# A change to a kernel

A Trainium2 kernel in raw Bass. Each change is traced through the code before it is run; then its result is given, and at the end why.

## The inputs

From the reference program:

~~~python
D_MODEL = 1024
BATCH = 1
SEQ = 1024
DEPTH = 1
DEC_BATCH = 8
DEC_SEQ = 1
PAST_LEN = 256
PAGE_SIZE = 128
N_HEADS = 8
HEAD_DIM = 64
V_DIM = 2 * HEAD_DIM
QK_WIDTH = N_HEADS * 2 * HEAD_DIM
ATTN_WIDTH = N_HEADS * V_DIM
ROPE_THETA = 10000.0
Q_BLOCK = 128
POOL_WINDOWS = (2, 4, 8, 16)
POOL_GROUPS = len(POOL_WINDOWS)
POOL_GROUP_DIM = 128
POOL_WIDTH = POOL_GROUPS * POOL_GROUP_DIM
POOL_OUT_DIM = D_MODEL // POOL_GROUPS
POOL_BUF = max(POOL_WINDOWS) - 1
N_BRANCHES = 2
IN_COLS = 2 * QK_WIDTH + ATTN_WIDTH + POOL_WIDTH + N_BRANCHES * D_MODEL
N_GROUPS = 4
EXPERTS_PER_GROUP = 4
N_EXPERTS = N_GROUPS * EXPERTS_PER_GROUP
TOP_K_IN_GROUP = 2
EXPERT_FF = D_MODEL // 4
LN_EPS = 1e-5
SUBLN_EPS = 1e-5
N_MOD = 6
kernel_name = "hybrid_pool_diffattn_hmoe_decode_step"
~~~

The reference program's inputs, by name, type and shape:

~~~text
x_prompt: float32 [1, 1024, 1024]
x_sample: float32 [8, 1, 1024]
cache_k: float32 [1, 20, 128, 8, 2, 64]
cache_v: float32 [1, 20, 128, 8, 128]
state_pool: float32 [1, 8, 15, 512]
page_table: int32 [8, 2]
c_prompt: float32 [1, 1024]
c_sample: float32 [8, 1024]
w_ada: float32 [1, 1024, 6144]
b_ada: float32 [1, 6144]
w_in: float32 [1, 1024, 5632]
lambda_q1: float32 [1, 64]
lambda_k1: float32 [1, 64]
lambda_q2: float32 [1, 64]
lambda_k2: float32 [1, 64]
subln_g: float32 [1, 128]
w_pool: float32 [1, 4, 128, 256]
pool_scale: float32 [1, 1024]
w_out: float32 [1, 1024, 1024]
ln1_g: float32 [1, 1024]
ln1_b: float32 [1, 1024]
w_group: float32 [1, 1024, 4]
b_group: float32 [1, 4]
w_router: float32 [1, 1024, 16]
b_router: float32 [1, 16]
w_e_gate: float32 [1, 16, 1024, 256]
w_e_up: float32 [1, 16, 1024, 256]
w_e_down: float32 [1, 16, 256, 1024]
ln2_g: float32 [1, 1024]
ln2_b: float32 [1, 1024]
~~~

## The kernel

This version passes the check below. Parts that the changes do not touch are left out, as marked.

~~~python
from contextlib import ExitStack
import numpy as np
import concourse.bass as bass
from concourse import mybir
F32 = mybir.dt.float32
F32R = mybir.dt.float32r
BF16 = mybir.dt.bfloat16
I32 = mybir.dt.int32
U32 = mybir.dt.uint32
ALU = mybir.AluOpType
ACT = mybir.ActivationFunctionType
AX = mybir.AxisListType
P = 128
D = 1024
KC = D // P
SEQ = 1024
NS = 8
T = SEQ + NS
PIECE = T // 3
NT = SEQ // P
H = 8
# ... lines 22 to 36 left out
SLOT_TILES = (2 * T + NE * (P - 1)) // P
# ... lines 38 to 43 left out
for _n, _w in (("ident", 128), ("mask", 128), ("tri", 128), ("half", 2), ("lane", 8), ("delta", 64), ("coef_a", 1), ("coef_b", 1),
               ("corr", 64), ("sel", 8), ("tok", 9), ("start", SLOT_TILES), ("valid", 9), ("dec", 4), ("eps", 1), ("ones", 128), ("row", 128)):
# ... lines 46 to 49 left out
def constants():
# ... lines 51 to 68 left out
    valid = np.ones((P, NT + 1))
# ... lines 70 to 72 left out
    put("eps", EPS)
    put("ones", 1.0)
# ... lines 75 to 81 left out
    def __init__(self, sem, per, first=0):
        self.sem, self.per, self.first = sem, per, first
    def wait(self, eng, h, k):
        eng.wait_ge(self.sem, h * self.per + (self.first + k + 1))
    def wait_first(self, eng, k):
        eng.wait_ge(self.sem, k + 1)
class Again:
    def __init__(self, sem, last):
        self.sem, self.last = sem, last
    def wait(self, eng, value):
        eng.wait_ge(self.sem, self.last + value)
class Chain:
    def __init__(self, eng, sem):
        self.eng, self.sem, self.base, self.n = eng, sem, 0, 0
# ... lines 96 to 118 left out
def _build(nc, ctx, I, O):
# ... lines 120 to 123 left out
    def dram(name, shape, dt=F32):
        return nc.dram_tensor(name, shape, dt, kind="Internal").ap()
# ... lines 126 to 145 left out
    def const(name):
        a, b = CONST_COLS[name]
        return cst[:, a:b]
    ident, ones = const("ident"), const("ones")
    S = ctx.enter_context(nc.psum_tensor("S", [P, 2048], F32))
    T0 = ctx.enter_context(nc.psum_tensor("T0", [P, 512], F32))
    AB = ctx.enter_context(nc.psum_tensor("AB", [P, 1024], F32))
    OB = ctx.enter_context(nc.psum_tensor("OB", [P, 512], F32))
    TB = [T0, AB[:, 0:512]]
    PB = AB[:, 512:1024]
    Sb = [S[:, 512 * i:512 * i + 512] for i in range(4)]
# ... lines 157 to 170 left out
    ks = smp.take(8)
    sE = smp.take(16, 8, 2)
    sT = smp.take(32, 2, 16)
    wsum = smp.take(16, 2, 8)
    dgw = smp.take(8)
    stat = smp.take(12, 2, 6)
    mv = smp.take(2)
    rstd1 = smp.take(1)
    pt = sb("pt", [1, 16], I32)
    mod_d = dram("mod_d", [9, NMOD * D])
# ... lines 181 to 186 stand in the diff
    x_p = I["x_prompt"].rearrange("b s d -> (b s) d")
    x_s = I["x_sample"].rearrange("b s d -> (b s) d")
    w_in = I["w_in"][0].rearrange("(k p) n -> p k n", p=P)
    w_ada = I["w_ada"][0].rearrange("(k p) n -> p k n", p=P)
    y_p = O[0].rearrange("b s d -> (b s) d")
    y_s = O[1].rearrange("b s d -> (b s) d")
    nk_p = O[2].rearrange("l b (t p) h m d -> (l b) p t h (m d)", p=P)
    nv_p = O[3].rearrange("l b (t p) h d -> (l b) p t h d", p=P)
    nk_s = O[5].rearrange("l b s h m d -> (l s) b h (m d)")
    nv_s = O[6].rearrange("l b s h d -> (l s) b h d")
# ... lines 197 to 207 left out
    cossin = f.take(2 * T, 2, T)
# ... lines 209 to 234 left out
    hT = [r.take(KC * T, KC, T) for _ in range(2)]
# ... lines 236 to 252 left out
    f.take(2 * T)
    ubuf = [f.take(16 + T) for _ in range(2)]
    sA = f.take(16 + SEQ)
    sB = f.take(16 + SEQ)
    pooled = f.take(T)
    poolo = [f.take(T) for _ in range(2)]
# ... lines 259 to 269 left out
    plr = [r1.take(T) for _ in range(2)]
# ... lines 271 to 288 left out
    f.take(2 * T)
# ... lines 290 to 292 left out
    gate0 = [f.take(PIECE) for _ in range(2)]
    gate1 = f.take(T)
    poolc = f.take(T)
    O32 = f.take(T)
    sqr = f.take(T)
# ... lines 298 to 300 left out
    q32, k32, v32 = f.take(T), f.take(T), f.take(T)
    assert f.at - 3 * T >= ada_one + KC * AW // 2 - KC * P
    swp = [f.take(PIECE) for _ in range(2)]
# ... lines 304 to 311 left out
    qb = sqr[:, 0:1024].rearrange("p (b f) -> p b f", b=8)
# ... lines 313 to 318 left out
    def ev(name, per, first=0):
        return Event(sem(name), per, first)
    s_ready, smax, exp_done, comb = ev("s_ready", 8), ev("smax", 8), ev("exp_done", 8), ev("comb", 8)
    t_ready, wt_hi, wt_lo, pv_done = ev("t_ready", 10), ev("wt_hi", 10), ev("wt_lo", 10), ev("pv_done", 10)
    o_copied = ev("o_copied", 4)
    kt_ready, kt_copied = ev("kt_ready", 5), ev("kt_copied", 5)
    qk_hi, qk_lo, v_hi, v_lo = ev("qk_hi", 1), ev("qk_lo", 1), ev("v_hi", 1), ev("v_lo", 1)
    sT_done, sT_ready = ev("sT_done", 1), ev("sT_ready", 1)
    q_st, qb_landed = sem("q_stored"), sem("q_everywhere")
    smx_done, sexp_done, pn_done = ev("smx_done", 1), ev("sexp_done", 1), ev("pn_done", 1)
# ... lines 329 to 335 stand in the diff
    poolc_landed = sem("poolc_landed")
    mg_st = sem("merged_stored")
    kout_st, vout_st, kvs_st = sem("kout_stored"), sem("vout_stored"), sem("kvs_stored")
    def at(a, n=D):
        return F[:, a:a + n]
    mt32 = [at(a).rearrange("p (k n) -> p k n", k=KC) for a in (0, 1024, 2064)]
    x3 = [at(3088), at(4112)]
    y3 = at(5136)
    x1t = [at(6160), at(17128)]
    g1b, l1g, l1b, sc2b, sh2b = at(7872), at(18160), at(16096), at(19192), at(20216)
# ... lines 346 to 358 left out
    lanes_ready, lanes_copied = Again(pnT_ready.sem, H), Again(w8_done.sem, H)
    assert f.at <= NF - 18 * SLOT_TILES - P
    r3 = Pool_(R, NR)
    wo = [r3.take(KC * D, KC, D) for _ in range(2)]
    r3.at = 2 * KC * T
    mhl = [[r3.take(D, KC, P) for _ in range(2)] for _ in range(3)]
    WB = [AB[:, :], S[:, 0:1024], S[:, 1024:2048]]
    off3 = resum[:, 0:1]
    TABLES = 13
    def at3(n):
        t = NT if n == 0 else n - 1
        return t, NS if n == 0 else P
# ... lines 371 to 377 stand in the diff
    m_hi, m_lo = sem("m_hi"), sem("m_lo")
    wout_ready, wout_used = sem("wout_ready"), sem("wout_used")
    var_done, std_done = sem("var_done"), sem("std_done")
    h2_done = sem("h2_done")
    x1_st, h2_st = [sem(f"x1_st{i}") for i in range(2)], [sem(f"h2_st{i}") for i in range(2)]
    h2T_ready, h2T_copied, rl_ready = sem("h2T_ready"), sem("h2T_copied"), sem("rl_ready")
    x1_ready = sem("x1_ready")
    w12 = sb("w12", [P, 18], F32)
    w1c, w2c = w12[:, 0:9], w12[:, 9:18]
    slot = [sb(f"slot{i}", [P, 9], U32) for i in range(2)]
# ... lines 388 to 456 left out
    x5_landed = [Again(ld_c, 48), Again(ld_x, 16 * 9), Again(ld_small, 16 * 8)]
    y5_landed = [Again(s_, 16 * (SLOT_TILES // 2)) for s_ in xg_landed] + [Again(sem(f"y5_landed{i}"), 0) for i in range(2, NT + 1)]
    out_st = Again(stT_ready, 1)
    tab5 = sem("tab5")
    mul5, sum5 = Again(h_full, 16), Again(ld_pool, 16)
    square_done, std5, mean_done, total_done = Again(h_hi, 17), Again(h_lo, 16), Again(xT_done, 16), Again(modT_copied, EARLY)
    out_ready, unit5 = Again(ada_done, NADA), Again(uT_copied, 8)
# ... lines 464 to 473 left out
    def kind(g):
        h, c = chunk_of(g // 3)
        return h, 3 * c + g % 3
    def step_pieces(h, i):
        first = 9 + 15 * h
        if h == H - 1:
            return [first + j for j in ((0,), (1,), (2,), (3,), (4, 5), (), (), ())[i]]
        return [first + j for j in ((0, 1), (2, 3), (4, 5), (6, 7), (8, 9), (10,), (11, 12), (13, 14))[i]]
    PBANK = (PB, TB[1])
    UBANK = (TB[1], TB[1], TB[1], Sb[0])
# ... lines 484 to 490 stand in the diff
        eng.wait_ge(w_hi.sem, U_CHUNKS + s + 1)
        eng.wait_ge(w_lo.sem, U_CHUNKS + s + 1)
    def raw_landed(s):
        return 16 * (U_CHUNKS // 2 + s // 2 + 1)
    def copied(eng, g):
        eng.wait_ge(piece_copied.sem, 3 * U_CHUNKS + g + 1)
    def ready(eng, g):
        eng.wait_ge(piece_ready.sem, 3 * U_CHUNKS + g + 1)
    def block_rows(h, i):
        return Wt[:, (8 * h + i) % 3, :]
# ... lines 501 to 508 left out
    def _(sp):
        with nc.allow_non_contiguous_dma(reason="small tables by feature"):
# ... lines 511 to 515 left out
            def ada(n):
# ... lines 517 to 522 left out
                sp.dma_start(badab[b][0:9, 0:AW], I["b_ada"][:, col:col + AW].to_broadcast([9, AW])).then_inc(ld_ada[b], 16)
# ... lines 524 to 536 left out
            for m, name in enumerate(("lambda_q1", "lambda_k1", "lambda_q2", "lambda_k2")):
                sp.dma_start(lamv[:, m, :], I[name].to_broadcast([P, 64])).then_inc(ld_small, 16)
# ... lines 539 to 573 left out
            def swap(g):
                h, n = kind(g)
                turn = 6 * h + n
                cols = slice((n % 3) * PIECE, (n % 3 + 1) * PIECE)
# ... lines 578 to 589 left out
                kt_copied.wait(sp, h, 1)
                sp.dma_start(nk_p[0, :, :, h:h + 1, :].rearrange("p t a d -> p t (a d)"), kout).then_inc(kout_st, 16)
                kt_copied.wait(sp, h, 4)
                sp.dma_start(nv_p[0, :, :, h:h + 1, :].rearrange("p t a d -> p t (a d)"), vt32).then_inc(vout_st, 16)
                sp.dma_start(nk_s[0, :, h:h + 1, :].rearrange("b a d -> b (a d)"), kso).then_inc(kvs_st, 16)
                sp.dma_start(nv_s[0, :, h:h + 1, :].rearrange("b a d -> b (a d)"), vso).then_inc(kvs_st, 16)
            def merged_stored(h):
                merged.wait(sp, h, 0)
                sp.dma_start(mg_d[h], poolc).then_inc(mg_st, 16)
            def queries_stored(h):
# ... lines 600 to 611 stand in the diff
                if k >= 5:
                    sp.wait_ge(wo_lo, k - 4)
                    sp.wait_ge(wo_hi, k - 4)
                sp.dma_start(wo32[b], wov[:, k, :]).then_inc(wo_landed[b].sem, 16)
            def columns3(n):
                b, (t, rows) = n % 3, at3(n)
                heads = 7 if n < 4 else 8
                if n >= 4:
                    sp.wait_ge(mg_st, 16 * H)
                if n >= 3:
# ... lines 622 to 631 left out
            def first_w_out():
# ... lines 633 to 639 left out
                table(brg[:, 0:4], I["b_group"].to_broadcast([P, 4]))
                table(brg[:, 4:20], I["b_router"].to_broadcast([P, 16]))
# ... lines 642 to 646 left out
            def first_columns():
                columns3(0)
                columns3(1)
                table(g1b, mod_d[0:1, 2 * D:3 * D].to_broadcast([P, D]))
            def last_tables():
# ... lines 652 to 654 left out
                table(l1b, I["ln1_b"].to_broadcast([P, D]))
# ... lines 656 to 662 left out
                for k, dst, src in ((5, l1g, I["ln1_g"]), (6, sc2b, mod_d[0:1, 4 * D:5 * D]), (7, sh2b, mod_d[0:1, 3 * D:4 * D])):
                    sp.wait_ge(wo_hi, k + 1)
                    sp.wait_ge(wo_lo, k + 1)
                    table(dst, src.to_broadcast([P, D]))
# ... lines 667 to 673 left out
            page_of = [sp.value_load(pt[0:1, n:n + 1], min_val=0, max_val=N_PHYS - 1) for n in range(16)]
            sp.wait_ge(ada_done, NADA)
            pages(0, ck, k_landed)
            sp.wait_ge(u_st, 16 * 8)
            for b in range(3):
                sp.wait_ge(ada_st[b], 16 * ABUF[EARLY:].count(b))
            queries_everywhere(0)
            for h in range(H):
                for i in range(8):
                    if i == 1:
# ... lines 684 to 689 stand in the diff
                        merged_stored(h - 1)
                    if i == 5:
                        if h < H - 1:
                            queries_everywhere(h + 1)
                        if h:
                            sp.wait_ge(mg_st, 16 * h)
                        else:
                            for b in range(2):
                                sp.wait_ge(pool_st[b], 16 * 4)
                        sp.dma_start(poolc, pool_d[h]).then_inc(poolc_landed, 16)
# ... lines 700 to 765 left out
            sp.dma_start(g2b, mod_d[0:1, 5 * D:6 * D].to_broadcast([P, D])).then_inc(tab5, 16)
            sp.dma_start(l2g, I["ln2_g"].to_broadcast([P, D])).then_inc(tab5, 16)
            sp.dma_start(l2b, I["ln2_b"].to_broadcast([P, D])).then_inc(tab5, 16)
# ... lines 769 to 786 left out
            for t in range(NT + 1):
                out_ready.wait(sp, t + 1)
                sp.dma_start(y_p[t * P:(t + 1) * P, :] if t < NT else y_s, ya[t][0:P if t < NT else NS, :]).then_inc(out_st.sem, 16)
                if t == 2:
                    sp.dma_start(x5[NT][0:NS, :], x1_d[SEQ:T, :]).then_inc(x5_landed[2].sem, 16)
# ... lines 792 to 794 left out
    def _(pe):
        mm, tr = nc.tensor.matmul, nc.tensor.transpose
        def mm3(out, w, m, start=True, stop=True):
            mm(out, w[0], m[1], start=start, stop=False)
            mm(out, w[1], m[0], start=False, stop=False)
            return mm(out, w[0], m[0], start=False, stop=stop)
        pe.wait_ge(ld_c, 48)
        pe.wait_ge(silu_done, 1)
        for k in range(KC):
            last = tr(TB[0][:, 9 * k:9 * k + 9], crow[0:9, k * P:(k + 1) * P], ident[0:9, 0:9])
        last.then_inc(cT_done, 1)
        pe.wait_ge(cT_copied, 1)
        def ada(n, bank):
            pe.wait_ge(ld_ada[ABUF[n]], 32 * ada_turn(n))
            for k in range(KC):
                for j in range(LANES):
                    last = mm(bank[32 * j:32 * j + 9, 0:LW], sTc[:, k, :], adaw[ABUF[n]][:, k, LW * j:LW * j + LW],
                              start=(k == 0), stop=(k == KC - 1), skip_group_check=True)
# ... lines 813 to 820 left out
        def x_columns(q):
            for m in range(4 * q, 4 * q + 4):
# ... lines 823 to 826 left out
                for t in range(4):
                    last = tr(TB[m % 2][:, t * P:(t + 1) * P], xr[:, 4 * (m % 2) + t, (m // 2) * P:(m // 2 + 1) * P], ident)
                last.then_inc(xT_done, 1)
        for n in range(EARLY):
            if n >= 4:
                pe.wait_ge(ada_row, n - 3)
            ada(n, Sb[n % 4])
# ... lines 834 to 843 left out
        def late(n):
# ... lines 845 to 847 left out
            bank = Sb[2 + n % 2]
            for k in range(KC):
                for j in range(LANES):
                    last = mm(bank[32 * j:32 * j + 9, 0:LW], sTc[:, k, :], adaw[ABUF[n]][:, k, LW * j:LW * j + LW],
                              start=(k == 0), stop=(k == KC - 1), skip_group_check=True)
# ... lines 853 to 856 left out
        def piece(b, s, bank, low):
            x = [t[:, :, s * PIECE:(s + 1) * PIECE] for t in hT]
            for k in range(KC):
                mm(bank[:, 0:PIECE], whl[b][0][:, k, :], x[1][:, k, :], start=(k == 0), stop=False)
                mm(bank[:, 0:PIECE], whl[b][0][:, k, :], x[0][:, k, :], start=False, stop=False)
            low()
            for k in range(KC):
                last = mm(bank[:, 0:PIECE], whl[b][1][:, k, :], x[0][:, k, :], start=False, stop=(k == KC - 1))
            return last
        def state_columns():
            pe.wait_ge(ld_pool, 16)
            for g in range(4):
                last = tr(TB[0][:, 120 * g:120 * g + 120], stt[0:120, g * P:(g + 1) * P], ident[0:120, 0:120])
            last.then_inc(stT_ready, 1)
        def turn_u(g):
# ... lines 872 to 875 left out
            tr(UBANK[g][0:NS, P:2 * P], ubuf[g % 2][:, 16 + SEQ:16 + T], ident).then_inc(uT_ready, 1)
        def pooling(g):
            pe.wait_ge(pool_split, 2 * (g + 1))
            pe.wait_ge(pl_hi, 2 * (g + 1))
            for c in range(2):
                for s in range(3):
# ... lines 882 to 884 left out
                    mm3(POOLBANK[n][:, 0:PIECE], [w[:, c * P:(c + 1) * P] for w in wpr],
                        [x[:, s * PIECE:(s + 1) * PIECE] for x in plr]).then_inc(pool_ready, 1)
        for g in range(4):
            w_hi.wait_first(pe, g)
            for s in range(3):
# ... lines 890 to 892 left out
                piece(g % 2, s, Sb[n % 2], lambda: w_lo.wait_first(pe, g)).then_inc(piece_ready.sem, 1)
# ... lines 894 to 913 left out
        def kv_rows(h, n):
# ... lines 915 to 919 left out
            bank = Sb[1 + 2 * (n % 2)]
# ... lines 921 to 924 left out
            else:
                tr(bank[0:NS, 0:P], k32[:, SEQ:T], ident)
                last = tr(bank[0:NS, P:2 * P], v32[:, SEQ:T], ident)
            last.then_inc(kt_ready.sem, 1)
        def scores(h, i):
            if i:
                exp_done.wait(pe, h, i - 1)
            else:
                qk_hi.wait(pe, h, 0)
                qk_lo.wait(pe, h, 0)
# ... lines 935 to 941 stand in the diff
                for x, y in ((0, 1), (1, 0), (0, 0)):
                    for m in range(2):
                        half = slice(HD * m, HD * m + HD)
                        mm(S[:, m * SEQ + a:m * SEQ + a + n], qhl[x][half, i * P:(i + 1) * P], khl[y][half, a:a + n],
                           start=(x == 0 and y == 1), stop=(x == 0 and y == 0), skip_group_check=True)
            for m in range(2):
                last = mm(S[:, m * SEQ + i * P:m * SEQ + L], identb[:, :], maskb[:, :], start=False, stop=True, skip_group_check=True)
            last.then_inc(s_ready.sem, 1)
        def turn(h, n):
            p, g = group(n)
# ... lines 952 to 958 stand in the diff
            elif n == 3:
                sexp_done.wait(pe, h, 0)
            elif n == 5:
                w8_done.wait(pe, h, 0)
            elif n == 6:
                osT_copied.wait(pe, h, 0)
            else:
                wt_lo.wait(pe, h, n - 1)
            below = ((0, 0), (0, 1), (1, 1)) if g == p else ((0, 0), (0, 1), (1, 0), (1, 1))
            for place, (j, t) in enumerate(below):
                last = tr(TB[0][:, place * P:(place + 1) * P],
                          block_rows(h, 2 * p + t)[:, (2 * g + j) * P:(2 * g + j + 1) * P], ident)
            last.then_inc(t_ready.sem, 1)
        def product(h, n):
            p, g = group(n)
            if n == 0:
                v_lo.wait(pe, h, 0)
                if h:
                    o_copied.wait(pe, h - 1, 3)
            elif g == 0:
                o_copied.wait(pe, h, p - 1)
            wt_lo.wait(pe, h, n)
            for j in range(2):
                skip = P if g == p and j == 1 else 0
                last = mm3(OB[:, skip:256], [v[:, 2 * g + j, :] for v in vhl], [w[:, 256 * j:256 * j + 256 - skip] for w in wt[n % 2]],
                           start=(g == 0 and j == 0), stop=(g == p and j == 1))
            last.then_inc(pv_done.sem, 1)
        def squares(h):
# ... lines 987 to 999 stand in the diff
            for j in range(2):
                tr(TB[0][0:16, j * P:(j + 1) * P], sT[:, j, :], ident)
            mm(TB[0][0:16, PAST:PAST + 1], sE[:, :, :], ones[:, 0:1], start=True, stop=True).then_inc(sT_ready.sem, 1)
        def page_columns(h):
            pn_done.wait(pe, h, 0)
            wt_lo.wait(pe, h, 4)
            for j in range(2):
                tr(TB[0][:, j * 16:j * 16 + 16], ps32[0:16, j * P:(j + 1) * P], ident[0:16, 0:16])
            mm(TB[0][0:NS, 32:33], const("sel")[0:16, :], ps32[0:16, PAST:PAST + 1], start=True, stop=True).then_inc(pnT_ready.sem, 1)
        def page_values(h):
            w8_done.wait(pe, h, 0)
            wt_lo.wait(pe, h, 5)
            pe.wait_ge(v_landed, (h + 1) * 256)
            mm(TB[0][0:NS, 0:P], dgw[0:NS, :], vso, start=True, stop=False, skip_group_check=True)
            for r in range(4):
                for j in range(4):
                    last = mm(TB[0][32 * j:32 * j + NS, 0:P], W8[:, 4 * r + j, :], KV[:, 4 * r + j, :],
                              start=(r == 0 and j > 0), stop=(r == 3), skip_group_check=True)
            last.then_inc(os_ready.sem, 1)
        def sample_columns(h):
            os_copied.wait(pe, h, 0)
            mm(TB[0][:, 0:NS], os32, const("lane"), start=True, stop=True).then_inc(osT_ready.sem, 1)
        def unit(n, k, halves=(0, 1)):
            rows = at3(n)[1]
            if k == 0:
# ... lines 1025 to 1029 left out
                else:
                    exp_done.wait(pe, H - 1, 7)
                if n == 2 and 0 in halves:
                    ln_done.wait(pe, H - 1, 0)
            if k == KC - 1:
                mb_hi.wait(pe, n + 1)
                mb_lo.wait(pe, n + 1)
# ... lines 1037 to 1050 left out
        for h in range(H):
            for i in range(8):
# ... lines 1053 to 1055 left out
                def filler():
                    if todo:
                        todo.pop(0)()
                scores(h, i)
                if i == 0:
                    filler()
# ... lines 1062 to 1068 left out
                    filler()
# ... lines 1070 to 1077 left out
                        product(h - 1, 7)
                if i == 1:
                    if h:
                        turn(h - 1, 8)
                    filler()
                    if h:
                        product(h - 1, 8)
                        turn(h - 1, 9)
                    filler()
                    if h:
                        product(h - 1, 9)
# ... lines 1089 to 1097 stand in the diff
                    filler()
                if i == 4:
                    turn(h, 1)
                    filler()
                    product(h, 1)
                    turn(h, 2)
                    filler()
                    product(h, 2)
                if i == 5:
                    page_rows(h)
                    filler()
                if i == 6:
                    turn(h, 3)
                    filler()
                    product(h, 3)
                    turn(h, 4)
                    filler()
                    product(h, 4)
                    page_columns(h)
                if i == 7:
                    turn(h, 5)
                    filler()
                    product(h, 5)
                    page_values(h)
                    filler()
# ... lines 1123 to 1141 left out
        def project(n, q, ks):
# ... lines 1143 to 1147 left out
            if n == 3 and ks[-1] == KC - 1:
                mb_hi.wait(pe, 4)
                mb_lo.wait(pe, 4)
# ... lines 1151 to 1164 left out
        def router(n):
# ... lines 1166 to 1169 left out
            for r in range(2):
                for j in range(4):
                    last = mm(lane_bank[n % 2][32 * j:32 * j + 32, 0:rows], wrg_wide[4 * r + j], h2T[:, 4 * r + j, 0:rows],
                              start=(r == 0), stop=(r == 1), skip_group_check=True)
            last.then_inc(lanes_ready.sem, 1)
        def logits(n):
            t, rows = at3(n)
            lanes_copied.wait(pe, n + 1)
            mm(OB[0:rows, 20 * t:20 * t + 20], lane_sum[n % 2][:, 0:rows], lane_sel, start=True, stop=True, skip_group_check=True).then_inc(rl_ready, 1)
# ... lines 1179 to 1197 left out
        turn_rows3(8, 1, Sb[0])
# ... lines 1199 to 1202 left out
        mm(TB[1][:, 0:160], onesb[:, :], Mb[:, :], start=True, stop=True)
        mm(T0[:, 0:160], trib[:, :], Mb[:, :], start=True, stop=True).then_inc(pos_ready, 1)
        for c in range(2):
            pe.wait_ge(onehots, c + 1)
            for t in range(NT + 1):
                n, rows = 9 * c + t, P if t < NT else NS
                last = mm(OB[:, 0:SLOT_TILES], row_hot[0:rows, n, :], tile_tok[0:rows, n, :], start=(n == 0), stop=(n == 17))
        last.then_inc(idx_ready, 1)
        stage_end(pe, 1)
        def turn_rows(n, b, landed, later):
# ... lines 1213 to 1215 left out
            for k in range(KC):
                last = tr(TB[k // 4][:, (k % 4) * P:(k % 4 + 1) * P], xg[b][:, k * P:(k + 1) * P], ident)
# ... lines 1218 to 1220 left out
        def gate_up(n, b, later):
# ... lines 1222 to 1225 left out
            for q in range(2):
# ... lines 1227 to 1229 left out
                for k in range(4 * q, 4 * q + 4):
                    last = mm3(Sb[b], [x[:, k, :] for x in hg[b]], [w[:, k, :] for w in gu[b]], start=(k == 0), stop=(k == KC - 1))
# ... lines 1232 to 1239 left out
        def down(n, b, later):
# ... lines 1241 to 1246 left out
            for q in range(2):
                for c in range(2):
                    last = mm3(Sb[2 + q], [a[:, c, :] for a in aT], [w[:, c, 512 * q:512 * q + 512] for w in dn[b]],
                               start=(c == 0), stop=(c == 1))
            last.then_inc(dn_used, 1)
        def tile4(n, b, landed, before, more=True):
# ... lines 1253 to 1260 left out
        for c in range(2):
            for t in range(NT + 1):
                n, rows = 9 * c + t, P if t < NT else NS
                last = mm(PB[:, 0:SLOT_TILES], row_hot[0:rows, n, :].bitcast(F32), tile_w[0:rows, n, :], start=(n == 0), stop=(n == 17))
# ... lines 1265 to 1277 left out
        for t in range(NT + 1):
# ... lines 1279 to 1283 left out
            for q in range(2):
                cols = slice(512 * q, 512 * q + 512)
                mm(bank[0:rows, cols], aident[0:rows, 0:rows], x5[t][0:rows, cols], start=True, stop=False)
            mul5.wait(pe, t + 1)
            for q in range(2):
                cols = slice(512 * q, 512 * q + 512)
                last = mm(bank[0:rows, cols], ident[0:rows, 0:rows], ya[t][0:rows, cols], start=False, stop=True)
            last.then_inc(sum5.sem, 1)
    @block.scalar
    def _(act):
# ... lines 1294 to 1297 left out
        def act_(out, in_, func=ACT.Copy, **kw):
            return nc.scalar.activation(out, in_, func, **kw)
# ... lines 1300 to 1309 left out
        for m in range(16):
            h_hi_part(m)
            if m == 11:
                act.wait_ge(lam_sum, 1)
                act_(lamt[:, 0:2], lamt[:, 2:4], ACT.Exp).then_inc(lam_exp, 1)
                w_split(0)
        act.wait_ge(hs_ready, 1)
        act_(hT[0][:, :, SEQ:T], hs32).then_inc(h_hi, 1)
# ... lines 1318 to 1335 left out
        def pool_rows(g):
            for c in range(2):
# ... lines 1338 to 1340 left out
                for s in range(3):
                    n = 3 * ch + s
                    act.wait_ge(pool_ready, n + 1)
                    act_(poolo[c][:, s * PIECE:(s + 1) * PIECE], POOLBANK[n][:, 0:PIECE], ACT.Copy, scale=pscale[:, ch:ch + 1])\
# ... lines 1345 to 1347 left out
        def late(n):
# ... lines 1349 to 1351 left out
            for j in range(LANES):
                last = act_(modrow[ABUF[n]][0:9, LW * j:LW * j + LW], Sb[2 + n % 2][32 * j:32 * j + 9, 0:LW])
            last.then_inc(late_copied, 1)
        def split(s):
            act.wait_ge(w_landed[s % 2], raw_landed(s))
            if s >= 2:
                ready(act, 3 * (s - 2) + 2)
            act_(whl[s % 2][0], wraw2[s % 2]).then_inc(w_hi.sem, 1)
        def take(g):
            h, n = kind(g)
            cols = slice((n % 3) * PIECE, (n % 3 + 1) * PIECE)
# ... lines 1363 to 1369 stand in the diff
                if h < H - 1:
                    merged.wait(act, h - 1, 0)
                else:
                    kt_ready.wait(act, h, 4)
            ready(act, g)
            bank = PBANK[g % 2][:, 0:PIECE]
            if n < 9:
                act_((q32, k32, v32)[n // 3][:, cols], bank).then_inc(piece_copied.sem, 1)
            elif n < 12:
                turn = 3 * h + n - 9
# ... lines 1380 to 1386 left out
                act_(gate0[turn % 2] if h < H - 1 else q32[:, cols], bank, ACT.Tanh, scale=0.5).then_inc(piece_copied.sem, 1)
            else:
                act_((gate1 if h < H - 1 else k32)[:, cols], bank, ACT.Tanh, scale=0.5).then_inc(piece_copied.sem, 1)
            if g % 3 == 2 and g // 3 + 2 < N_CHUNKS and g != 8:
                split(g // 3 + 2)
        def rows(h, n):
# ... lines 1393 to 1402 left out
            bank = Sb[1 + 2 * (n % 2)]
# ... lines 1404 to 1408 left out
        def operands_qk(h):
# ... lines 1410 to 1412 left out
            act_(qhl[0], q32[:, 0:SEQ], ACT.Copy, scale=SCALE)
            act_(khl[0], k32[:, 0:SEQ]).then_inc(qk_hi.sem, 1)
        def operands_v(h):
# ... lines 1416 to 1418 left out
            act_(vhl[0], vt32).then_inc(v_hi.sem, 1)
        def exps(h, i):
# ... lines 1421 to 1424 left out
            act_(Pr[:, 0, 0:L], S[:, 0:L], ACT.Exp, bias=nmax[:, 0:1], accum_out=esum[:, 0:1])
            act_(Pr[:, 1, 0:L], S[:, SEQ:SEQ + L], ACT.Exp, bias=nmax[:, 1:2], accum_out=esum[:, 1:2]).then_inc(exp_done.sem, 1)
        def weights(h, n):
# ... lines 1428 to 1430 left out
            act_(wt[n % 2][0][:, 0:turned(n)], TB[0][:, 0:turned(n)]).then_inc(wt_hi.sem, 1)
        def outputs(h, p):
            pv_done.wait(act, h, (p + 1) * (p + 2) // 2 - 1)
            if p == 0 and h:
                merged.wait(act, h - 1, 0)
            act_(O32[:, 256 * p:256 * p + 256], OB[:, 0:256]).then_inc(o_copied.sem, 1)
        def squares(h):
            o_copied.wait(act, h, 3)
            osT_copied.wait(act, h, 0)
            if h < H - 1:
# ... lines 1441 to 1449 stand in the diff
            smx_done.wait(act, h, 0)
            act_(ps32[0:16, 0:PAST + 1], TB[0][0:16, 0:PAST + 1], ACT.Exp, scale=SCALE, bias=snm[0:16, :], accum_out=sss[0:16, :]).then_inc(sexp_done.sem, 1)
        def sample_rows(h):
            os_ready.wait(act, h, 0)
            for j in range(4):
                last = act_(os32[32 * j:32 * j + NS, :], TB[0][32 * j:32 * j + NS, 0:P])
            last.then_inc(os_copied.sem, 1)
        def sample_columns(h):
            osT_ready.wait(act, h, 0)
            act_(O32[:, SEQ:T], TB[0][:, 0:NS]).then_inc(osT_copied.sem, 1)
# ... lines 1460 to 1471 left out
        def last_hi(n):
            t, rows = at3(n)
            act_(mhl[n % 3][0][:, 7, 0:rows], poolc[:, t * P:t * P + rows]).then_inc(mb_hi.sem, 1)
# ... lines 1475 to 1477 left out
        for g in range(4):
# ... lines 1479 to 1483 left out
            for s in range(3):
                n = 3 * g + s
                piece_ready.wait_first(act, n)
                act_(ubuf[g % 2][:, 16 + s * PIECE:16 + (s + 1) * PIECE], Sb[n % 2][:, 0:PIECE]).then_inc(piece_copied.sem, 1)
# ... lines 1488 to 1508 left out
        for h in range(H):
            for i in range(8):
                todo = step_pieces(h, i)
                def filler():
                    if todo:
                        take(todo.pop(0))
                if i == 0:
# ... lines 1516 to 1518 left out
                    filler()
# ... lines 1520 to 1523 left out
                    filler()
                    for n in range(2, 5):
                        rows(h, n)
                if i == 1:
                    if h:
                        weights(h - 1, 8)
                    exps(h, i)
                    filler()
                    if h:
                        weights(h - 1, 9)
                    filler()
                if i == 2:
                    if h:
                        outputs(h - 1, 3)
                        squares(h - 1)
                    exps(h, i)
# ... lines 1540 to 1550 stand in the diff
                    outputs(h, 0)
                    weights(h, 1)
                    exps(h, i)
                    filler()
                    weights(h, 2)
                    filler()
                    if h == H - 1:
                        w_out_hi(0)
                if i == 5:
                    outputs(h, 1)
                    exps(h, i)
                    page_exps(h)
                    filler()
# ... lines 1564 to 1567 left out
                if i == 6:
                    weights(h, 3)
                    exps(h, i)
                    filler()
                    weights(h, 4)
                    filler()
# ... lines 1574 to 1577 left out
                if i == 7:
# ... lines 1579 to 1582 left out
                    filler()
                    outputs(h, 2)
                    sample_rows(h)
                    filler()
# ... lines 1587 to 1596 left out
        inverse_rms(H - 1)
# ... lines 1598 to 1607 left out
        def deviation(n):
            rows = at3(n)[1]
            act.wait_ge(var_done, n + 1)
            act_(rstd1[0:rows, :], mv[0:rows, 1:2], ACT.Sqrt, bias=const("eps")[0:rows, :]).then_inc(std_done, 1)
        def normal(n):
# ... lines 1613 to 1616 left out
            act_(x1t[n % 2][0:rows, :], y3[0:rows, :], ACT.Identity, scale=rstd1[0:rows, :], bias=off3[0:rows, :]).then_inc(norm3_done.sem, 1)
# ... lines 1618 to 1701 left out
        columns(8, 1, Sb[0])
# ... lines 1703 to 1705 left out
        act_(rt36[0], rt36[1], ACT.Exp).then_inc(route_exp_done, 1)
        act.wait_ge(route_exp, 2)
        act_(r9[2], r9[3], ACT.Exp).then_inc(route_exp_done, 1)
# ... lines 1709 to 1716 left out
        def silu4(n, b, later):
# ... lines 1718 to 1720 left out
            act_(silu, Sb[b][:, 0:FF], ACT.Silu).then_inc(silu_ok, 1)
        def rows_out(n, b, i, st):
# ... lines 1723 to 1725 left out
            act_(yv[b], S[:, 1024:2048], ACT.Copy, scale=wslot[:, bass.ds(i + b * HALF, 1)] if not isinstance(i, int) else wslot[:, i + b * HALF:i + b * HALF + 1]).then_inc(y_copied, 1)
# ... lines 1727 to 1733 left out
        def rows_hi(n, b):
            for q in range(2):
                act.wait_ge(xgT_ready, n * 2 + (q + 1))
                act_(hg[b][0][:, 4 * q:4 * q + 4, :], TB[q][:, :].rearrange("p (a b) -> p a b", a=4)).then_inc(hg_hi, 1)
# ... lines 1738 to 1743 left out
        def tile4(n, b, i, before, more=True):
# ... lines 1745 to 1776 left out
        def squared(t):
            rows = P if t < NT else NS
            mean_done.wait(act, t + 1)
            act_(WB[t % 3][0:rows, :], WB[t % 3][0:rows, :], ACT.Square, bias=nmean5[t % 3][0:rows, :], accum_out=square5[t % 3][0:rows, :]).then_inc(square_done.sem, 1)
            square_done.wait(act, t + 1)
            act_(rstd5[t % 3][0:rows, :], square5[t % 3][0:rows, :], ACT.Sqrt, scale=1.0 / D, bias=const("eps")[0:rows, :]).then_inc(std5.sem, 1)
        act_(rstd5[0], const("eps"), ACT.Sqrt)
# ... lines 1784 to 1789 left out
    def _(dve):
# ... lines 1791 to 1803 left out
        V(nc.vector.tensor_copy(maskb[:, :], const("mask")))
        V(nc.vector.tensor_copy(identb[:, :], ident))
        V(nc.vector.tensor_copy(trib[:, :], const("tri")))
        V(nc.vector.tensor_copy(onesb[:, :], ones))
        dve.wait_ge(cT_done, 1)
        nc.vector.tensor_copy(sTc, TB[0][:, 0:72].rearrange("p (a b) -> p a b", a=8)).then_inc(cT_copied, 1)
        def h_part(m):
# ... lines 1811 to 1813 left out
            mark(TS(h32[m % 2], TB[m % 2][:, :], modT[:, 8 + m // 2, 0:1], modT[:, m // 2, 0:1], ALU.mult, ALU.add), h_full, m + 1)
# ... lines 1815 to 1825 left out
        for n in range(EARLY):
            ada_sum(n, Sb[n % 4])
# ... lines 1828 to 1845 left out
        V(TT(coef, const("coef_b"), neglam, ALU.mult))
        V(TT(coef, coef, const("coef_a"), ALU.add))
# ... lines 1848 to 1850 left out
        V(TT(hT[1][:, :, SEQ:T], hs32, hT[0][:, :, SEQ:T].bitcast(F32), ALU.subtract))
# ... lines 1852 to 1857 left out
        mark(nc.vector.tensor_copy(stall, TB[0][:, 0:480].rearrange("p (g n) -> p g n", g=4)), stT_copied, 1)
        def pooled_rows(g, win):
# ... lines 1860 to 1866 left out
            V(TT(cur[:, 16:32], cur[:, 16:32], const("corr")[:, 16 * g:16 * g + 16], ALU.mult))
            V(STT(out=pooled[:, 0:SEQ], in0=cur[:, 16:16 + SEQ], scalar=1.0 / win, in1=ub[:, 16:16 + SEQ], op0=ALU.mult, op1=ALU.subtract))
            V(rsum(ssum, stall[:, g, :].rearrange("p (b r) -> p b r", b=NS)[:, :, 16 - win:BUF]))
            us = ub[:, 16 + SEQ:16 + T]
            V(TT(ssum, ssum, us, ALU.add))
            mark(STT(out=pooled[:, SEQ:T], in0=ssum, scalar=1.0 / win, in1=us, op0=ALU.mult, op1=ALU.subtract), pooled_done, g + 1)
# ... lines 1873 to 1878 left out
        def rope(g):
            h, n = kind(g)
            turn = 6 * h + n
            cols = slice((n % 3) * PIECE, (n % 3 + 1) * PIECE)
# ... lines 1883 to 1887 left out
        def operands_qk(h):
            piece_rope.wait(dve, h, 5)
            V(nc.vector.tensor_copy(qs, q32[:, SEQ:T]))
            V(nc.vector.tensor_copy(ks, k32[:, SEQ:T]))
# ... lines 1892 to 1894 left out
        def operands_v(h):
            v_hi.wait(dve, h, 0)
# ... lines 1897 to 1905 left out
        def combine(h, i):
            L = (i + 1) * P
            exp_done.wait(dve, h, i)
# ... lines 1909 to 1915 left out
            w = rows[:, 0:L]
            V(TS(w, Pr[:, 0, 0:L], resum[:, 0:1], None, ALU.mult))
            STT(out=w, in0=Pr[:, 1, 0:L], scalar=resum[:, 1:2], in1=w, op0=ALU.mult, op1=ALU.add).then_inc(comb.sem, 1)
        def weights(h, n):
            wt_hi.wait(dve, h, n)
            cols = slice(0, turned(n))
            TT(wt[n % 2][1][:, cols], TB[0][:, cols], wt[n % 2][0][:, cols].bitcast(F32), ALU.subtract).then_inc(wt_lo.sem, 1)
        def page_products(h):
            if h == 0:
                dve.wait_ge(u_st, 16 * 8)
# ... lines 1926 to 1932 stand in the diff
                row = qb[:, 4 * q:4 * q + 4, :].rearrange("p b (o f) -> p b o f", o=1).to_broadcast([P, 4, 2, P])
                TT(kv, kv, row, ALU.mult).then_inc(qbc_used.sem, 1)
        def page_scores(h):
            qbc_used.wait(dve, h, 1)
            for j in range(PAGES):
                V(rsum(sT[:, j, :].rearrange("p (b m) -> p b m", m=2),
                       KV.rearrange("p (b j) (m d) -> p b j m d", j=2, m=2)[:, :, j]))
            V(TT(qs, qs, ks, ALU.mult))
            TT(sE, qs.rearrange("p (b o) -> p b o", o=1).to_broadcast([P, 8, 2]),
               const("half").rearrange("p (o m) -> p o m", o=1).to_broadcast([P, 8, 2]), ALU.mult).then_inc(sT_done.sem, 1)
        def page_max(h):
            sT_ready.wait(dve, h, 0)
            V(rmax(snm[0:16, :], TB[0][0:16, 0:PAST + 1]))
# ... lines 1946 to 1951 left out
        def page_columns(h):
            pnT_ready.wait(dve, h, 0)
            V(rsum(wsum.rearrange("p j b -> p (j b)"), TB[0][:, 0:32].rearrange("p (n m) -> p n m", m=2)))
            V(TT(W8.rearrange("p (b j) c -> p b j c", j=2),
                 const("delta").rearrange("p (b o c) -> p b o c", b=8, o=1).to_broadcast([P, 8, 2, 8]),
                 wsum.rearrange("p j (b o) -> p b j o", o=1).to_broadcast([P, 8, 2, 8]), ALU.mult))
            TS(dgw[0:NS, :], ident[0:NS, 0:NS], TB[0][0:NS, 32:33], None, ALU.mult).then_inc(w8_done.sem, 1)
        def pool_gate(h, k):
            turn = 3 * h + k
            copied(dve, 9 + 15 * h + (k if h == H - 1 else 9 + k))
            if k == 0:
                dve.wait_ge(poolc_landed, (h + 1) * 16)
            cols = slice(k * PIECE, (k + 1) * PIECE)
            STT(out=poolc[:, cols], in0=gate0[turn % 2] if h < H - 1 else q32[:, cols], scalar=1.0, in1=poolc[:, cols], op0=ALU.add, op1=ALU.mult).then_inc(gate0_used.sem, 1)
        def merge(h):
            copied(dve, 9 + 15 * h + (5 if h == H - 1 else 14))
            osT_copied.wait(dve, h, 0)
            sq_done.wait(dve, h, 0)
# ... lines 1970 to 1976 stand in the diff
        def tables3():
            chunk_split(dve, N_CHUNKS - 1)
            V(nc.vector.memset(rlv, 0.0))
            V(nc.vector.memset(Mb[:, :], 0.0))
            V(nc.vector.memset(segs, 1.0))
            V(nc.vector.memset(segs.rearrange("p (e j) -> p e j", e=16)[:, :, 0:1], 0.0))
            dve.wait_ge(tab_landed, 16 * TABLES)
            V(TT(lane_sel, ident[:, 0:20], ident[:, 32:52], ALU.add))
            for j in range(2, 4):
                V(TT(lane_sel, lane_sel, ident[:, 32 * j:32 * j + 20], ALU.add))
# ... lines 1987 to 1996 left out
        def last_lo(n):
            t, rows = at3(n)
            mb_hi.wait(dve, n + 1)
            TT(mhl[n % 3][1][:, 7, 0:rows], poolc[:, t * P:t * P + rows], mhl[n % 3][0][:, 7, 0:rows].bitcast(F32), ALU.subtract).then_inc(mb_lo.sem, 1)
# ... lines 2001 to 2152 left out
        V(TT(rlv[:, 0:NT, :], OB[:, 0:20 * NT].rearrange("p (t n) -> p t n", t=NT),
             brg.rearrange("p (o n) -> p o n", o=1).to_broadcast([P, NT, 20]), ALU.add))
        V(TT(rlv[0:NS, NT, :], OB[0:NS, 20 * NT:20 * NT + 20], brg[0:NS, :], ALU.add))
        def bc(a, n):
            return a.rearrange("p (t o) -> p t o", o=1).to_broadcast([P, 9, n])
        dec = const("dec").rearrange("p (o n) -> p o n", o=1).to_broadcast([P, 9, 4])
# ... lines 2159 to 2167 left out
        hg44 = oh_g.rearrange("p t (g o) -> p t g o", o=1).to_broadcast([P, 9, 4, 4])
# ... lines 2169 to 2176 left out
        for M, oh in ((M14, oh1), (M24, oh2)):
            V(TT(M, hg44, oh.rearrange("p t (o e) -> p t o e", o=1).to_broadcast([P, 9, 4, 4]), ALU.mult))
        V(TT(M12, M1, M2, ALU.add))
        mark(TT(Mb[:, :].rearrange("p (e j) -> p j e", e=16)[:, 1:10, :], M12, bc(const("valid"), 16), ALU.mult), m_mask, 1)
# ... lines 2181 to 2183 left out
        V(scan(pref, segs, TB[1][:, 0:160], 0.0, ALU.mult, ALU.add))
# ... lines 2185 to 2190 left out
        V(TT(slotf, slotf, base[:, 0:16].rearrange("p (o e) -> p o e", o=1).to_broadcast([P, 9, 16]), ALU.add))
# ... lines 2192 to 2200 left out
        tokens = const("tok").rearrange("p (t o) -> p t o", o=1).to_broadcast([P, 9, SLOT_TILES])
        V(TT(tile_hot, const("start").rearrange("p (o j) -> p o j", o=1).to_broadcast([P, 18, SLOT_TILES]),
             slot_b.to_broadcast([P, 18, SLOT_TILES]), ALU.is_equal))
        for c in range(2):
            half = slice(9 * c, 9 * c + 9)
            V(TT(row_hot[:, half, :], row_ids.rearrange("p (o r) -> p o r", o=1).to_broadcast([P, 9, P]),
                 slot_r[:, half, :].to_broadcast([P, 9, P]), ALU.is_equal))
# ... lines 2208 to 2214 left out
        TT(tile_w, tile_hot.bitcast(F32), w12[:, :].rearrange("p (n o) -> p n o", o=1).to_broadcast([P, 18, SLOT_TILES]), ALU.mult).then_inc(ws_ready, 1)
# ... lines 2216 to 2219 left out
        V(TT(tef, base[:, 1:17].rearrange("p (o e) -> p o e", o=1).to_broadcast([P, 32, 16]),
             const("start").rearrange("p (j o) -> p j o", o=1).to_broadcast([P, 32, 16]), ALU.is_le))
# ... lines 2222 to 2231 left out
        def gated(n, b, later):
# ... lines 2233 to 2235 left out
            TT(av, silu, Sb[b][:, FF:2 * FF], ALU.mult).then_inc(av_done, 1)
# ... lines 2237 to 2239 left out
        def rows_lo(n, b):
            for q in range(2):
                dve.wait_ge(hg_hi, n * 2 + (q + 1))
                TT(hg[b][1][:, 4 * q:4 * q + 4, :], TB[q][:, :].rearrange("p (a b) -> p a b", a=4),
# ... lines 2244 to 2248 left out
        def tile4(n, b, before, more=True):
# ... lines 2250 to 2396 left out
~~~

## The check

Each version is built for the chip and then run in the instruction-level simulator with its race detector on. The run must end, and the outputs must be finite and agree with the reference within bounds. A version can fail by a data race, a semaphore race, a deadlock, NaN or inf, wrong values, a read of memory that it has not written, or a refusal by the build. The simulator fills memory that was never written with NaN and refuses most reads of bytes that still belong to an earlier tile.

## Change 1, to the kernel above

~~~diff
--- before.py
+++ after.py
@@ -181,6 +181,7 @@
     pool_d = dram("pool_d", [8, P, T])
     mg_d = dram("mg_d", [8, P, T])
     q_d = dram("q_d", [H, NS * P])
+    rms_d = dram("rms_d", [H, T])
     x1_d = dram("x1_d", [T, D])
     h2_d = dram("h2_d", [T, D])
     y_d = dram("y_d", [SLOTS, D])
@@ -329,7 +330,7 @@
     qbc_used = ev("qbc_used", 2)
     pnT_ready, w8_done, os_ready, os_copied = ev("pnT_ready", 1), ev("w8_done", 1), ev("os_ready", 1), ev("os_copied", 1)
     osT_ready, osT_copied = ev("osT_ready", 1), ev("osT_copied", 1)
-    sq_done, ms_ready, ln_done, rst_done = ev("sq_done", 1), ev("ms_ready", 3), ev("ln_done", 3), ev("rst_done", 1)
+    sq_done, ms_ready, ln_done, rst_done = ev("sq_done", 1), ev("ms_ready", 1), ev("ln_done", 1), ev("rst_done", 1)
     gate0_used = ev("gate0_used", 3)
     merged = ev("merged", 1)
     k_landed, v_landed = sem("kpages_landed"), sem("vpages_landed")
@@ -371,7 +372,7 @@
     wo_landed = [Again(ld_ada[i], 32 * ABUF.count(i)) for i in range(3)] + [Again(swap_landed[i], 64 * 3 * H) for i in range(2)]
     x3_landed, X3 = pool_st, 16 * 4
     off3_done, norm3_done = Again(comb.sem, 8 * H), Again(wt_hi.sem, 10 * H)
-    mb_hi, mb_lo = Again(v_hi.sem, H), Again(qb_landed, 16 * H)
+    mb_hi, mb_lo = Again(v_hi.sem, H), Again(qb_landed, 16 * (2 * H - 1))
     wo_hi, wo_lo = sem("wo_hi"), sem("wo_lo")
     tab_landed = sem("tab_landed")
     m_landed = [Again(sem(f"m_landed{i}"), 0) for i in range(2)] + [Again(state_st, 16)]
@@ -484,7 +485,7 @@
     POOLBANK = [(TB[0], OB, PB)[n % 3] for n in range(18)] + [(TB[0], OB)[n % 2] for n in range(18, 24)]
     def late_after(n):
         return [EARLY + 2 + n + (n > 5) + (n > 8) + e for e in range(2 if n in (5, 8) else 1)]
-    SQBANK = (Sb[1], Sb[3], TB[0])
+    QUARTER = T // 4
     SQLAST = (Sb[2], OB, TB[0])
     LAST = 9 + 15 * (H - 1)
     def chunk_split(eng, s):
@@ -600,12 +601,17 @@
                 piece_rope.wait(sp, h, 2)
                 sp.dma_start(q_d[h].rearrange("(b f) -> f b", b=NS), q32[:, SEQ:T]).then_inc(q_st, 16)
             def queries_everywhere(h):
-                sp.wait_ge(q_st, 16 * (h + 1))
+                sp.wait_ge(q_st, 16 * max(2 * h, 1))
                 if h >= 1:
                     qbc_used.wait(sp, h - 1, 1)
                 if h >= 2:
                     merged.wait(sp, h - 2, 0)
                 sp.dma_start(sqr[:, 0:1024], q_d[h:h + 1].to_broadcast([P, NS * P])).then_inc(qb_landed, 16)
+            def rms_everywhere(h):
+                rst_done.wait(sp, h, 0)
+                sp.dma_start(rms_d[h].rearrange("(q n) -> q n", q=4), sqr[0:P:32, 0:QUARTER]).then_inc(q_st, 16)
+                sp.wait_ge(q_st, 16 * (2 * h + 3))
+                sp.dma_start(sqr, rms_d[h:h + 1].to_broadcast([P, T])).then_inc(qb_landed, 16)
             wov = I["w_out"][0].rearrange("(k p) n -> p k n", p=P)
             def w_out_chunk(k):
                 b = k % 5
@@ -684,6 +690,8 @@
                         rows_stored(h)
                         if h == H - 1:
                             first_w_out()
+                    if i == 3 and h:
+                        rms_everywhere(h - 1)
                     if i == 3 and h < H - 1:
                         queries_stored(h + 1)
                     if i == 4 and h:
@@ -935,7 +943,7 @@
                 if h:
                     exp_done.wait(pe, h - 1, 7)
             if i == 4 and h:
-                ln_done.wait(pe, h - 1, 1)
+                ln_done.wait(pe, h - 1, 0)
             L = (i + 1) * P
             for a in range(0, L, 512):
                 n = min(512, L - a)
@@ -952,7 +960,7 @@
             if g == 0:
                 comb.wait(pe, h, 2 * p + 1)
             if n == 1 and h:
-                ln_done.wait(pe, h - 1, 2)
+                ln_done.wait(pe, h - 1, 0)
             if n == 0:
                 if h:
                     wt_lo.wait(pe, h - 1, 9)
@@ -987,13 +995,16 @@
             sq_done.wait(pe, h, 0)
             if h < H - 1:
                 kt_copied.wait(pe, h + 1, 4)
-                wt_lo.wait(pe, h + 1, 0)
-            else:
-                wt_lo.wait(pe, h, 9)
-                o_copied.wait(pe, h, 3)
-                exp_done.wait(pe, h, 7)
+                for q in range(4):
+                    last = mm(Sb[1][32 * q:32 * q + 32, 0:QUARTER], ones[:, 0:32], sqr[:, q * QUARTER:(q + 1) * QUARTER],
+                              start=True, stop=True, skip_group_check=True)
+                last.then_inc(ms_ready.sem, 1)
+                return
+            wt_lo.wait(pe, h, 9)
+            o_copied.wait(pe, h, 3)
+            exp_done.wait(pe, h, 7)
             for c in range(3):
-                mm((SQBANK if h < H - 1 else SQLAST)[c][:, 0:PIECE], ones, sqr[:, c * PIECE:(c + 1) * PIECE], start=True, stop=True).then_inc(ms_ready.sem, 1)
+                mm(SQLAST[c][:, 0:PIECE], ones, sqr[:, c * PIECE:(c + 1) * PIECE], start=True, stop=True).then_inc(ms_ready.sem, 1)
         def page_rows(h):
             sT_done.wait(pe, h, 0)
             wt_lo.wait(pe, h, 2)
@@ -1089,9 +1100,9 @@
                 if i == 2:
                     turn(h, 0)
                     filler()
-                    filler()
                     if h:
                         squares(h - 1)
+                    filler()
                 if i == 3:
                     filler()
                     product(h, 0)
@@ -1363,7 +1374,7 @@
             if n in (0, 3) and h:
                 qk_lo.wait(act, h - 1, 0)
             if n == 2 and h:
-                act.wait_ge(q_st, 16 * h)
+                act.wait_ge(q_st, 32 * h)
             if n in (3, 6) and h:
                 kt_ready.wait(act, h - 1, 4)
             if n == 12 and h:
@@ -1441,9 +1452,15 @@
                 qbc_used.wait(act, h + 1, 1)
             act_(sqr, O32, ACT.Square).then_inc(sq_done.sem, 1)
         def inverse_rms(h):
+            if h < H - 1:
+                ms_ready.wait(act, h, 0)
+                act_(sqr[:, 0:QUARTER], Sb[1][:, 0:QUARTER], ACT.Ln, scale=1.0 / P, bias=const("eps")).then_inc(ln_done.sem, 1)
+                ln_done.wait(act, h, 0)
+                act_(sqr[:, 0:QUARTER], sqr[:, 0:QUARTER], ACT.Exp, scale=-0.5).then_inc(rst_done.sem, 1)
+                return
             for c in range(3):
                 ms_ready.wait(act, h, c)
-                act_(sqr[:, c * PIECE:(c + 1) * PIECE], (SQBANK if h < H - 1 else SQLAST)[c][:, 0:PIECE], ACT.Ln, scale=1.0 / P, bias=const("eps")).then_inc(ln_done.sem, 1)
+                act_(sqr[:, c * PIECE:(c + 1) * PIECE], SQLAST[c][:, 0:PIECE], ACT.Ln, scale=1.0 / P, bias=const("eps")).then_inc(ln_done.sem, 1)
             ln_done.wait(act, h, 2)
             act_(sqr, sqr, ACT.Exp, scale=-0.5).then_inc(rst_done.sem, 1)
         def page_exps(h):
@@ -1540,11 +1557,11 @@
                     weights(h, 0)
                     filler()
                     operands_v(h)
+                    if h:
+                        inverse_rms(h - 1)
                     filler()
                 if i == 3:
                     exps(h, i)
-                    if h:
-                        inverse_rms(h - 1)
                     filler()
                     filler()
                 if i == 4:
@@ -1926,7 +1943,7 @@
                 for b in range(3):
                     dve.wait_ge(ada_st[b], 16 * ABUF[EARLY:].count(b))
                 V(nc.vector.memset(os32, 0.0))
-            dve.wait_ge(qb_landed, (h + 1) * 16)
+            dve.wait_ge(qb_landed, 16 * max(2 * h, 1))
             dve.wait_ge(k_landed, (h + 1) * 256)
             for q in range(2):
                 kv = KV[:, 8 * q:8 * q + 8, :].rearrange("p (b j) f -> p b j f", j=2)
@@ -1970,7 +1987,10 @@
             V(STT(out=O32, in0=gate1 if h < H - 1 else k32, scalar=1.0, in1=O32, op0=ALU.add, op1=ALU.mult))
             if h == H - 1:
                 tables3()
-            rst_done.wait(dve, h, 0)
+            if h < H - 1:
+                dve.wait_ge(qb_landed, 16 * (2 * h + 3))
+            else:
+                rst_done.wait(dve, h, 0)
             V(STT(out=O32, in0=sqr, scalar=sublng, in1=O32, op0=ALU.mult, op1=ALU.mult))
             gate0_used.wait(dve, h, 2)
             TT(poolc, poolc, O32, ALU.add).then_inc(merged.sem, 1)
~~~

### Trace

1. The hunks, in order.
- `rms_d`: a new DRAM tensor of shape [8, 1032].
- `ms_ready` and `ln_done`: the per-head count falls from 3 to 1.
- `mb_lo`: its base on `qb_landed` goes from 16·8 = 128 to 16·15 = 240.
- `SQBANK` goes and `QUARTER` = 1032/4 = 258 comes.
- SP: `queries_everywhere` waits `q_st` at `16 * max(2 * h, 1)`. The new `rms_everywhere` raises `q_st` and `qb_landed`. It is called at i == 3 for h ≥ 1, before `queries_stored(h + 1)`.
- PE: two `ln_done` indices become 0. `squares` writes four 32-partition strips of `Sb[1]` for h < 7, and it moves ahead of a filler.
- ACT: `take` waits `q_st` at `32 * h` in place of `16 * h`. `inverse_rms` works on `[:, 0:258]` and moves from i = 3 to i = 2.
- DVE: `page_products` and `merge` wait on new `qb_landed` values.

2. `rms_d` and its operands. Is the round trip legal and fully written? The store reads `sqr[0:P:32, 0:QUARTER]`, which is partitions 0, 32, 64 and 96 with 258 floats each. It writes `rms_d[h]` as (q n) with q = 4, so all 1032 elements are written. The load then reads all of `rms_d[h:h + 1]`, after the full increment on `q_st`. The partition step is in dim 0, as the Trainium skill's DMA page requires. This closes.

3. The `squares` strips. Each output starts at partition 32q, is 32 rows by 258 fp32 columns, and takes 1032 bytes of a 2 KiB bank. Strip q uses `ones[:, 0:32]` as stationary and one quarter of `sqr` as moving. Could one strip's `start=True` clear another strip's sum? The skill's PSUM page clears bits per bank × quadrant, and each strip is its own quadrant with a single matmul, so it cannot. All 128 partitions are written before ACT reads `Sb[1][:, 0:QUARTER]`. Strip q holds its sums replicated on 32 rows, so rows 0, 32, 64 and 96 carry the four quarters in order.

4. The counts on `ms_ready` and `ln_done`. Heads 0 to 6 raise each once, so head h waits for h + 1. Head 7 starts at 7, and its three raises reach 8, 9 and 10. `wait(h, c)` gives 7 + c + 1 = 8, 9 and 10. The index `ln_done.wait(act, h, 2)` gives 10. `ln_done.wait(pe, H - 1, 0)` in `unit` gives 8, which is head 7's first piece, the one that reads `SQLAST[0]`, `Sb[2]`. The counts agree.

5. The counts on `qb_landed`. SP issues queries 0, queries 1 (h = 0, i = 5), rms 0 (h = 1, i = 3), queries 2, rms 1, and so on.
- The running values are 16, 32, 48, 64, 80.
- `page_products` waits for 16, 32, 64 at h = 0, 1, 2. These are queries 0, 1 and 2.
- `merge` waits for 48 at h = 0 and 80 at h = 1. These are rms 0 and rms 1.
- The last is rms 6 at h = 7, giving 8 + 7 = 15 DMAs, or 240. That matches the base of `mb_lo`.

6. The counts on `q_st` as SP sees them. `queries_stored(0)` gives 16 and `queries_stored(1)` at h = 0, i = 3 gives 32. Then rms 0 gives 48, `queries_stored(2)` 64, rms 1 80 and `queries_stored(3)` 96. `queries_everywhere(1)` waits for 32 and `queries_everywhere(2)` for 64. `rms_everywhere(0)` waits for 48 and `rms_everywhere(1)` for 80. So store k of the queries, for k ≥ 1, is the event at value 32·k. SP is consistent.

7. The same semaphore in `take`. The line is `if n == 2 and h:` followed by `act.wait_ge(q_st, 32 * h)`. Piece n = 2 covers columns 688 to 1031 and overwrites `q32[:, SEQ:T]`. The data that must have left is that of head h − 1, stored by `queries_stored(h - 1)`. By step 6 that store is 32·(h − 1), or 16 for h = 1. The new wait is 32·h, which is the store of head h itself. Does that store depend on this very piece?

8. First, which head does `h` name in `take`? It comes from `kind(g)`. `merge(0)` waits for piece 9 + 14 = 23 and `pool_gate(0, k)` for pieces 18 to 20. Pieces 0 to 8 are head 0's q, k and v, so pieces 9 to 17 are the next head's. The guard `qk_lo.wait(act, h - 1, 0)` for n = 0 and 3 also fits `h` as the piece's own head. Piece 11 is therefore head 1, n = 2. `step_pieces(0, 1)` gives pieces 11 and 12, so ACT meets piece 11 at h = 0, i = 1.

9. ACT at piece 11 waits for `q_st` ≥ 32. The raises available:
- `queries_stored(0)` gives 16.
- `queries_stored(1)` begins with `piece_rope.wait(sp, h, 2)`, the third rope of head 1. `rope` numbers its turns `6 * h + n`, so that is the rope of head 1, n = 2, on the columns that piece 11 fills.
- `rms_everywhere(0)` is at h = 1, i = 3, and SP issues it after `queries_stored(1)`.

The body of `rope` is partly left out. Still, its input for that turn is `q32` as written by `act_((q32, k32, v32)[n // 3][:, cols], bank)`, which stands after the blocked wait in ACT's own stream.

10. Could another raise bring `q_st` to 32 first? The printed SP loop calls `queries_stored(h + 1)` only at i == 3. The former wait `16 * (h + 1)` in `queries_everywhere`, in a version that passes, also shows one raise of 16 per head. No spare raise exists. The cycle is: ACT piece 11 waits for `q_st` 32, that needs the store of head 1's queries, that needs `piece_rope` for head 1, n = 2, and that needs piece 11. It closes on every schedule.

11. The rest of ACT is held behind this wait. `exps` for later blocks never issue, PE waits on `exp_done`, and SP stays at `queries_stored(1)`. `rms_everywhere`, the reordered `squares` and the shared use of `sqr` all lie at h = 1, i ≥ 2 and are never reached. Remaining places, briefly: `inverse_rms` at i = 2 follows `operands_v` on ACT, and PE issues `squares` at i = 2 behind `kt_copied`. No second cycle shows there in the printed lines.

12. Weighing. The new operands look legal, and the counts for `ms_ready`, `ln_done`, `qb_landed` and SP's `q_st` hold. The one wrong count is `32 * h` in `take`, one head too late: it waits for the store of data that the waiting piece has yet to produce. It is met at head 0, step 1, before any new data movement runs, so no race or wrong value can come earlier. The forecast is a deadlock.

Verdict before the run: it deadlocks (chance of passing: 3 in 100).

### Result

The version deadlocked.

~~~text
DeadlockException: Deadlock detected!
simulate(): machine quiescent with 52 timeline(s) still parked — deadlock:
  core 0 I-10498: parked on SemWait { wait: SyncWait { sync_type: semaphore, id: 170, ant_name: Some("q_stored"), wait_mode: sem_ge_imm, wait_value: Some(32), wait_reg: None }, receive_overhead_ns: 4 }
  core 0 I-12591: parked on SemWait { wait: SyncWait { sync_type: semaphore, id: 131, ant_name: Some("w_hi"), wait_mode: sem_ge_imm, wait_value: Some(10), wait_reg: None }, receive_overhead_ns: 7 }
  core 0 I-15086: parked on SemWait { wait: SyncWait { sync_type: semaphore, id: 211, ant_name: Some("h2T_ready"), wait_mode: sem_ge_imm, wait_value: Some(18), wait_reg: None }, receive_overhead_ns: 8 }
[cut]
~~~

## Trying a fix

Steps 7 to 10 found this fault: I-10498, parked on "q_stored" at 32, is the `take` wait with h = 1. The repair must wait for head h - 1's store: 16 for h = 1, 32 * (h - 1) afterwards. The message is cut.

~~~diff
--- before.py
+++ after.py
@@ -1375,5 +1375,5 @@
                 qk_lo.wait(act, h - 1, 0)
             if n == 2 and h:
-                act.wait_ge(q_st, 32 * h)
+                act.wait_ge(q_st, 16 * max(2 * h - 2, 1))
             if n in (3, 6) and h:
                 kt_ready.wait(act, h - 1, 4)
~~~

The wait becomes 16, 32, 64, up to 192 for h = 1 to 7, each raised before `take` needs it. The next raise is ordered after it: head 1's store needs that piece, and each later RMS store needs `inverse_rms`, which follows on ACT. The untested RMS round trip, the shared `sqr` and the earlier `inverse_rms` now run for the first time; left-out lines around them are the main risk, though the printed waits look complete. Chance of passing: 80 in 100.

The patched version passed the check.

The pass confirms that the new `take` wait ends and that the strips, the `rms_d` round trip and the earlier `inverse_rms` run together without a race in the simulator; it proves none of them alone, and the patched version was not run on a chip. The patch cures the fault: it names the store that the overwrite needs and adds no later one. It gives up no part of the change.

## Why change 1 failed

A wait whose only remaining increments depend on the waiting instruction never ends; this follows from the code. Before the change `q_st` rose once per head, so `16 * h` named the store of head h − 1, whose source `q32[:, SEQ:T]` the piece overwrites. The second kind of store made that count too low from h = 3 on. The change put `32 * h` in its place, which names the store of head h itself, and that store needs the waiting piece. A chip would hang too, since its engines also synchronise through these semaphores (not run).

The trace in hindsight. The forecast was right. Steps 7 to 10 decided it: step 7 found the wait one head too late, and step 9 tied that store to the piece that waits. The printed part of the message does not confirm where step 11 has PE and SP stop; SP probably stops earlier, at the `swap` of piece 11, which likely comes before `queries_stored(1)`. PE probably stops earlier too, at piece 13 in i = 2, since `PBANK[g % 2]` gives that piece the bank of piece 11, which ACT has not copied; the wait itself is left out. `queries_everywhere(1)` also waits for 32, but SP reaches it only after it has issued head 1's store, so the parked wait at 32 is the one in `take`. Step 9 rested partly on the left-out body of `rope`, and step 10 on left-out SP lines for the absence of a spare raise; the parked wait settles the second. The patched version, which differs from the failing one in this one line, shows that the strips, `rms_d` and the `qb_landed` counts hold together in the simulator.

To carry over. When a second kind of DMA starts raising a semaphore, recount every wait on it by naming the exact store each must cover, and check that this store does not depend on the waiting instruction.
